# A change to a kernel

A Trainium2 kernel in raw Bass. Each change is traced through the code before it is run; then its result is given, and at the end why.

## The inputs

From the reference program:

~~~python
D_MODEL = 1024
BATCH = 1
SEQ = 512
DEPTH = 2
CHUNK = 64
N_MIXERS = 2
HEAD_SIZE = 64
N_HEADS = D_MODEL // HEAD_SIZE
D_FF = 4 * D_MODEL
CONV_WIDTH = 3
D_DECAY_LORA = 64
D_AAA_LORA = 64
D_MV_LORA = 32
D_GATE_LORA = 160
N_CONV_LAYERS = (DEPTH + 1) // 2
N_RWKV_LAYERS = DEPTH // 2
N_VRES = max(N_RWKV_LAYERS - 1, 0)
N_MOD = 6
NORM_EPS = 1e-6
GN_EPS = 64e-5
DEPTH_2 = 1
N_MEM = 256
RET_HEADS = 4
RET_DV = D_MODEL // 2 // RET_HEADS
RET_DK = RET_DV // 2
RET_QK_W = RET_HEADS * RET_DK
RET_V_W = RET_HEADS * RET_DV
DIFF_HEADS = 4
DIFF_DH = D_MODEL // 2 // DIFF_HEADS // 2
DIFF_DV = 2 * DIFF_DH
DIFF_QK_W = DIFF_HEADS * 2 * DIFF_DH
DIFF_V_W = DIFF_HEADS * DIFF_DV
MIX_W = RET_V_W + DIFF_V_W
IN_COLS = 2 * RET_QK_W + 2 * RET_V_W + 2 * DIFF_QK_W + DIFF_V_W
XATTN_HEADS = 4
XATTN_DH = D_MODEL // XATTN_HEADS
D_FF_2 = ((8 * D_MODEL // 3 + 127) // 128) * 128
RET_CHUNK = 128
Q_BLOCK = 128
ROPE_BASE = 10000.0
EPS = 1e-6
_drawn_inputs = setup_inputs
def setup_inputs(seed=0):
    out = dict(first_inputs(seed))
    for name, value in second_inputs(seed + 1).items():
        if name != "x":
            out[name + "_2"] = value
    return out
def setup_inputs(seed=0):
    import zlib
    import numpy as np
    out = dict(_drawn_inputs(seed))
    spreads = {}
    factors = {'rw_w1': 8.0,
     'rw_w2': 8.0,
     'rw_a0': 6.881,
     'rw_a1': 6.792,
     'rw_a2': 6.791,
     'rw_k_k': 2.892,
     'rw_ln_w': 6.559,
     'rw_ln_b': 8.0,
     'ffn1_norm_2': 6.202,
     'mix_norm_2': 3.218,
     'ret_out_norm_2': 8.0,
     'diff_lq1_2': 4.721,
     'diff_lk1_2': 8.0,
     'diff_out_norm_2': 25.355,
     'xattn_norm_2': 8.0,
     'mem_norm_2': 8.0,
     'ffn2_norm_2': 21.338,
     'final_norm_2': 8.016}
    for name, (base, spread) in spreads.items():
        noise = np.random.default_rng([zlib.crc32(name.encode()), seed]).standard_normal(out[name].shape)
        drawn = base * np.exp(spread * noise) if base else spread * noise
        out[name] = __import__('jax').numpy.asarray(drawn.astype(out[name].dtype))
    for name, factor in factors.items():
        out[name] = (out[name] * factor).astype(out[name].dtype)
    return out
~~~

## The kernel

This version passes the check below. Parts that the changes do not touch are left out, as marked.

~~~python
from contextlib import ExitStack
import math
from concourse import mybir
F32 = mybir.dt.float32
F32R = mybir.dt.float32r
U32 = mybir.dt.uint32
ALU = mybir.AluOpType
ACT = mybir.ActivationFunctionType
AX = mybir.AxisListType.X
MUL, ADD, SUB, MAXO = ALU.mult, ALU.add, ALU.subtract, ALU.max
VECS = ["g00", "g01", "g10", "g11", "final_g", "cw0", "cw1", "cw2",
        "mu0", "mu1", "mu2", "mu3", "mu4", "mu5", "w0", "a0", "k_k", "k_a", "r_k", "ln_w", "ln_b",
# ... lines 13 to 73 left out
    def up(self, sem, *events, by=1):
        self.count[sem] += by
        for e in events:
            self.value[e] = (self.sems[sem], self.count[sem])
        return self.sems[sem], by
    def at(self, *event):
        return self.value[event] if self.counted else (None, 0)
# ... lines 81 to 84 left out
    def wait_ge(self, sem, value):
        if self.eng is not None and self.passed.get(sem.name, 0) < value:
            self.passed[sem.name] = value
            self.eng.wait_ge(sem, value)
class Counted:
    def then_inc(self, sem, by):
        return self
# ... lines 92 to 96 left out
class Banks:
    def __init__(self):
        self.place = {}
        self.again()
    def again(self):
        self.turn = 0
        self.before = {}
        self.held = set()
    def take(self, key, hold=False):
        while self.turn in self.held:
            self.turn = (self.turn + 1) % 8
        b = self.turn
        self.turn = (b + 1) % 8
        if hold:
            self.held.add(b)
        earlier, self.before[b], self.place[key] = self.before.get(b), key, b
        return b, earlier
    def take_two(self, key, hold=False):
# ... lines 115 to 117 left out
        self.turn = (b + 2) % 8
        earlier = [self.before[i] for i in (b, b + 1) if i in self.before]
        self.before[b] = self.before[b + 1] = key
        self.place[key] = b
# ... lines 122 to 124 left out
    def release(self, key, n=1):
        for i in range(n):
            self.held.discard(self.place[key] + i)
# ... lines 128 to 134 left out
    at = [[] for _ in range(25)]
# ... lines 136 to 145 left out
    for hf, i in enumerate([10, 14]):
# ... lines 147 to 154 left out
def scan_order():
    rounds = [[] for _ in range(9 * 3 + 18 + 6)]
    for c in range(4):
        end = 9 * c + 18
        for u in range(2):
            for i, x in enumerate(["ls", "u", "state", "y"]):
                if not (c == 3 and u) and (c + u < 4 or x != "state"):
                    rounds[end + 4 * u + i].append(("through", c, u, x))
    for c in range(4):
        for i, x in enumerate(["pa", "px", "pk", "w"] + [x + str(lv) for lv in range(5) for x in "pqt"][:-1]):
            rounds[9 * c + i] += [("group", c, 0, x), ("group", c, 1, x)]
        for i, x in enumerate(["at", "kt"]):
            rounds[9 * c + (4 if c else 10) + i].append(("turned", c, x))
    for f in range(8):
        rounds[f // 3].append(("turn", f))
        rounds[f].append(("bonus", f, 0))
        rounds[f + 1].append(("bonus", f, 1))
        rounds[f + 2].append(("bonus", f, 2))
    for c in range(2):
        for i, x in enumerate(["squares", "sums", "root", "spread", "apply"]):
            rounds[9 * c + 26 + i].append(("norm", c, x))
    rounds[44].append(("gate_in",))
    rounds[46] += [("norm", 2, "squares"), ("gate_weights", 0)]
    rounds[48] += [("norm", 2, "sums"), ("norm", 2, "root")]
    out = [x for row in rounds for x in row]
    out += [("through", 3, 1, "ls"), ("gate_weights", 1), ("through", 3, 1, "u"), ("norm", 2, "spread"), ("gate", 0),
# ... lines 181 to 196 left out
    at = [[] for _ in range(30)]
# ... lines 198 to 225 left out
    at[18] = [("out", 0), ("out", 1)] + at[18] + [("out", 2)] + [("spread", "diff", hh) for hh in range(3)]
# ... lines 227 to 240 left out
    at = [[] for _ in range(20)]
# ... lines 242 to 260 left out
def build(nc, D, out):
    ctx = ExitStack()
    with ctx:
# ... lines 264 to 271 left out
        S = Signals({n: ctx.enter_context(nc.semaphore("s_" + n)) for n in names})
        B = Banks()
        ps = ctx.enter_context(nc.psum_tensor("ps", [128, 8, 512], F32))
# ... lines 275 to 277 left out
        ident = sb("ident", [128, 128])
        bones = sb("bones", [128, 128])
        cen = sb("cen", [128, 128])
# ... lines 281 to 288 left out
        fct = sb("fct", [128, 8, 8])
# ... lines 290 to 298 left out
        WK = RG + 40960
# ... lines 300 to 319 left out
        ML = [at_("M%df" % i, WK + 32800 + 32768 * i, [128, 8, 512]) for i in range(2)]
        MW = {n: at_("M" + n, WK + o, [128, 8, 512]) for n, o in (("d", 49184), ("a", 65568), ("g", 81952))}
        LR = at_("LR", WK + 16416, [128, 2, 8, 512])
        VY = at_("VY", WK + 49184, [128, 2, 8, 512])
        KVA = at_("KVA", WK + 81952, [128, 3, 8, 512])
# ... lines 325 to 345 left out
        L, R = LR[:, 0], LR[:, 1]
        K, V, A = KVA[:, 0], KVA[:, 1], KVA[:, 2]
        one = eps6[:, 0:1]
# ... lines 349 to 357 left out
        VT = VY[:, 0].rearrange("p a t -> p (a t)").rearrange("p (c n) -> p c n", c=4)
        YT = VY[:, 1]
# ... lines 360 to 362 left out
        ST = nb(18)
        Wkb = [nb(12, 1024), nb(10, 1024), nb(14, 1024)]
        U = sqa[:, 2:4].rearrange("p a t -> p (a t)")
# ... lines 366 to 370 left out
        bc = lambda m, n: m.rearrange("p (o t) -> p o t", o=1).to_broadcast([128, n, m.shape[1]])
        over = lambda m, n: m.rearrange("p (o q t) -> p o q t", o=1, q=1).to_broadcast([128, 2, n, m.shape[1]])
        mA, mR, m1 = [over(msk[:, 64 * i:64 * i + 64], 4) for i in (0, 1, 3)]
        mT = over(msk[:, 128:192], 8)
        id2 = bc(msk[:, 256:320], 8)
# ... lines 376 to 381 stand in the diff
        c64 = lambda x: x.rearrange("p (c t) -> p c t", t=64)
        by64 = lambda x: x.rearrange("p (n t) -> p n t", t=64)
        jf = lambda x: x.rearrange("p (j f t) -> p j f t", j=2, f=4)
        fj = lambda x: x.rearrange("p (f j t) -> p j f t", j=2, f=4)
        half = lambda u: slice(64 * u, 64 * u + 64)
# ... lines 387 to 411 left out
        def taken(*key):
            return ps[:, B.place[key]]
        def taken_two(*key):
            return ps[:, B.place[key]:B.place[key] + 2]
        def odd(x, n):
            return x.rearrange("p (n two b) -> p n two b", two=2, b=n)[:, :, 1]
        def pe_program(pe, on):
            def bank(*key, hold=False):
                b, earlier = B.take(key, hold)
                if earlier is not None:
                    on.wait_ge(*S.at("free", *earlier))
                return ps[:, b]
# ... lines 424 to 492 left out
            def turn(o, x, events, sem, cols=4):
                for j in range(cols):
                    t = pe.transpose(o[:, 128 * j:128 * j + 128], x(j), ident[:, :])
                t.then_inc(*S.up(sem, *events))
# ... lines 497 to 554 left out
            def ready(c, f):
# ... lines 556 to 558 left out
                on.wait_ge(*S.at("R", f))
            def pair_bank(part, c, hf, lv=0):
                return taken_two(part, c, lv) if hf else bank_two(part, c, lv)
            def group(c, hf, part):
                g = 2 * c + hf
                XT, TT, Pm, Mak = XTb[c % 2], TTb[g % 4], Pb[c % 2], Makb[g % 4]
                T = units(Tb[c % 3], hf)
                fs = [4 * hf + i for i in range(4)]
                tokens = lambda u: slice(128 * c + 64 * u, 128 * c + 64 * u + 64)
                if part in ("pa", "pk"):
                    o, x = bank_two(part, c, hf), A if part == "pa" else K
                    for i, f in enumerate(fs):
# ... lines 571 to 577 stand in the diff
                    o = pair_bank("px", c, hf)
                    for i, f in enumerate(fs):
# ... lines 580 to 600 stand in the diff
                    if part[0] == "p":
                        o = pair_bank("p", c, hf, lv)
                        on.wait_ge(*S.at("XT", c))
                        on.wait_ge(*S.at("T", c, hf, lv - 1))
# ... lines 605 to 613 stand in the diff
                    if part[0] == "q":
                        o = pair_bank("q", c, hf, lv)
                        on.wait_ge(*S.at("TT", c, hf, lv - 1))
                        on.wait_ge(*S.at("P", c, lv))
                        for i in range(4):
# ... lines 619 to 626 stand in the diff
                        turned(c, hf, lv)
            def tokens_first(c, part):
# ... lines 629 to 635 stand in the diff
                on.wait_ge(*S.at("T", c, hf, lv))
                turn(o, lambda i: T[:, 128 * i:128 * i + 128], [("full", "tt", c, hf, lv)], "mm_scan")
            def through(c, u, part):
# ... lines 639 to 706 stand in the diff
                if part == "sums":
                    o = bank("gsum", c)
                    on.wait_ge(*S.at("gsq", c))
                    for f in range(8):
                        t = pe.matmul(o[:, 2 * f:2 * f + 2], gsq[:, f], bones[:, 0:128:64], start=True, stop=True)
                    t.then_inc(*S.up("mm_scan", ("full", "gsum", c)))
                if part == "spread":
                    o = taken_two("gn", c) if c == 3 else bank_two("gn", c)
                    on.wait_ge(*S.at("grec", c))
                    for f in range(8):
                        for p in range(2):
                            n = 16 * c + 2 * f + p
                            t = pe.matmul(o[half(p), f // 4, 128 * (f % 4):128 * (f % 4) + 128], ur[:, n:n + 1].to_broadcast([128, 64]),
                                          ident[:, :], start=True, stop=True)
                    t.then_inc(*S.up("mm_scan", ("full", "gn", c)))
                    if c == 3:
                        B.release(("gn", c), 2)
            def gate_out(m):
# ... lines 725 to 728 left out
                for k in range(2):
                    on.wait_ge(*S.at("lo", u + k))
                    on.wait_ge(*S.at("ghlo", k))
                    s, w = SLOT[u + k], slice(128 * m, 128 * m + 128)
# ... lines 733 to 736 left out
            for x in SCAN:
                if x[0] == "norm":
                    group_norm(*x[1:])
                if x[0] == "gate":
                    gate_out(x[1])
                if x[0] == "turned":
                    tokens_first(*x[1:])
                if x[0] == "turn":
# ... lines 745 to 752 stand in the diff
                    on.wait_ge(*S.at("bn", f))
                    o = bank("bonus", f)
                    pe.matmul(o, bones[:, :], sqt[f % 2], start=True, stop=True).then_inc(*S.up("mm_scan", ("full", "bonus", f)))
                if x[0] == "group":
                    group(*x[1:])
                if x[0] == "through":
                    through(*x[1:])
            for m in range(8):
                B.release(("gw2", m))
# ... lines 762 to 789 left out
            def attend(what, *x):
# ... lines 791 to 808 left out
                if what == "read":
                    n = x[0]
                    hh, q = ITEMS[n]
                    if q == 0:
                        bank("o", "ret", hh, hold=True)
                        on.wait_ge(*S.at("vt", 4 + hh))
# ... lines 815 to 937 left out
        def act_program(act, on):
# ... lines 939 to 1063 left out
            def mix_first(t):
# ... lines 1065 to 1069 left out
                dst = ML[i][:, f] if t // 8 in (0, 4) else MW[i][:, f]
# ... lines 1071 to 1098 left out
            def value(m):
                on.wait_ge(*S.at("full", "wv", m))
                act.activation(V[:, m], taken("wv", m), ACT.Copy).then_inc(*S.up("a_evac", ("V", m), ("free", "wv", m)))
# ... lines 1102 to 1112 left out
            act.activation(T64[half(0)], taken("da1", 0)[half(0)], ACT.Tanh).then_inc(*S.up("a_evac", ("inner", 0)))
# ... lines 1114 to 1121 left out
            for m in range(8):
# ... lines 1123 to 1126 left out
                act.activation(A[:, m], taken("aw2", m), ACT.Sigmoid, bias=vc("a0", m)).then_inc(*S.up("a_evac", ("A", m), ("free", "aw2", m)))
            dense("gb1", gated(1), lambda i: key_steps("gb1"))
            def keys(i):
                for what, f in KEYS[i]:
                    if what == "mix":
                        mix_high(f)
                    if what == "ex":
                        on.wait_ge(*S.at("used", LAST["gb1"]))
                        on.wait_ge(*S.at("lc2", f))
                        act.activation(K[:, f], X[:, f], ACT.Exp, scale=-SC).then_inc(*S.up("a_mix", ("ex", f)))
# ... lines 1137 to 1139 left out
                        on.wait_ge(*S.at("A", f))
                        act.activation(kab, A[:, f], ACT.Identity, scale=vc("k_a", f), bias=oka[:, f:f + 1]).then_inc(*S.up("a_mix", ("kab", f)))
                    if what == "key":
                        on.wait_ge(*S.at("full", "wk", f))
                        on.wait_ge(*S.at("mixb", 47))
                        act.activation(H8[:, f], taken("wk", f), ACT.Identity, scale=vc("k_k", f)).then_inc(*S.up("a_mix", ("kk", f)))
# ... lines 1146 to 1149 left out
                    if what == "lead":
                        on.wait_ge(*S.at("used", LAST["wk"]))
                        on.wait_ge(*S.at("fc", f))
                        on.wait_ge(*S.at("ex", f))
                        act.activation(c64(L[:, f])[:, :, 1:64], c64(X[:, f])[:, :, 0:63], ACT.Exp, scale=SC).then_inc(*S.up("a_mix", ("l1", f)))
                        act.activation(L[:, f, 0:512:64], lmid[:, f, :], ACT.Exp, scale=-SC).then_inc(*S.up("a_mix", ("l0", f)))
# ... lines 1156 to 1161 left out
            dense("wk", None, keys)
            dense("wr", None, lambda i: keys(i + 12))
            on.wait_ge(*S.at("fct"))
            act.activation(fct[:, :, :], fct[:, :, :], ACT.Exp, scale=SC).then_inc(*S.up("a_mix", ("fce",)))
            def moved(dst, src, *key, event):
                on.wait_ge(*S.at("full", *key))
                act.activation(dst, src, ACT.Copy).then_inc(*S.up("a_scan", event, ("free", *key)))
# ... lines 1169 to 1177 stand in the diff
                    moved(TTb[g % 4], taken("tt", c, hf, lv), "tt", c, hf, lv, event=("TT", c, hf, lv))
            def tokens_first(c, part):
                x = A if part == "at" else K
                on.wait_ge(*S.at("bn", 7))
                for hf in range(2):
                    moved(x[:, 4 * hf:4 * hf + 4, 128 * c:128 * c + 128], q4(taken(part, c, hf)), part, c, hf,
                          event=("turned", part, c, hf))
            def through(c, u, part):
                cc = 2 * c + u
# ... lines 1187 to 1198 stand in the diff
                        on.wait_ge(*S.at("full", "gsum", c - 1))
                    else:
                        on.wait_ge(*S.at("full", "bonus", 7))
                    on.wait_ge(*S.at("Y", c, 1))
                    act.activation(gsq, pair(c), ACT.Square).then_inc(*S.up("a_scan", ("gsq", c)))
                if part == "root":
                    on.wait_ge(*S.at("full", "gsum", c))
                    act.activation(ur[:, 16 * c:16 * c + 16], taken("gsum", c)[:, 0:16], ACT.Sqrt, scale=1.0 / 64,
                                   bias=eps6[:, 1:2]).then_inc(*S.up("a_scan", ("gr", c), ("free", "gsum", c)))
            for x in SCAN:
                if x[0] == "norm":
                    group_norm(*x[1:])
                if x == ("gate_in",):
                    on.wait_ge(*S.at("Y", 2, 1))
                    for j in range(2):
                        on.wait_ge(*S.at("gk", j))
                        act.activation(GHs[:, 0, j], GH[:, j], ACT.Copy).then_inc(*S.up("a_scan", ("ghhi", j)))
                if x[0] == "gate_weights":
                    ahead(HALT - 2 + x[1], len(WANT))
                if x[0] == "turned":
                    tokens_first(*x[1:])
                if x[0] == "bonus" and x[2] == 2:
                    f = x[1]
                    on.wait_ge(*S.at("V2", f))
                    act.activation(V[:, f], V[:, f], ACT.Identity, bias=vc("ln_b", f)).then_inc(*S.up("a_scan", ("V3", f)))
                if x[0] == "turn":
                    f = x[1]
                    moved(VT[:, :, 128 * f:128 * f + 128], taken("vt", f).rearrange("p (c n) -> p c n", c=4), "vt", f, event=("VT", f))
                if x[0] == "group":
                    group(*x[1:])
                if x[0] == "through":
                    through(*x[1:])
            ahead(FIRST["w_o"] - 2, len(WANT))
            for m in range(8):
                if m in (2, 4):
                    ahead(FIRST["w_o"] - 2 + m // 2, len(WANT))
                on.wait_ge(*S.at("og", m))
                act.activation(MX[0][0][:, m], YT[:, m], ACT.Copy).then_inc(*S.up("a_in", ("oghi", m)))
# ... lines 1237 to 1248 left out
            def ffn(n, tag):
                waiting = []
                def finish():
                    j = waiting.pop(0)
                    on.wait_ge(*S.at("h3", n, j))
                    act.activation(HID[:, 0, j], pr[2 * (j % 4) + 1], ACT.Copy).then_inc(*S.up("a_in", ("hhi", n, j)))
# ... lines 1255 to 1269 left out
            def attend(what, *x):
                if what == "vt":
                    k = x[0]
                    dst, c = (rvT, k - 4) if k < 8 else (dvT, k - 20)
                    on.wait_ge(*S.at("full", "turned", k))
                    act.activation(dst[:, :, 128 * c:128 * c + 128], q4(taken("turned", k)),
                                   ACT.Copy).then_inc(*S.up("a_attn", ("vt", k), ("free", "turned", k)))
# ... lines 1277 to 1279 left out
                if what == "store":
# ... lines 1281 to 1287 left out
                    act.activation(so(*x), taken("o", *x), ACT.Copy).then_inc(*S.up("a_attn", ("stored", *x), ("free", "o", *x)))
                if what == "dscore":
# ... lines 1290 to 1293 left out
                    elif n < 2:
                        on.wait_ge(*S.at("vt", 5 + 2 * n))
# ... lines 1296 to 1413 left out
        def dve_program(dve, on):
# ... lines 1415 to 1661 left out
            def keys(i):
                for what, f in KEYS[i]:
# ... lines 1664 to 1676 left out
                    if what == "factor":
# ... lines 1678 to 1681 left out
                        dve.tensor_tensor(K[:, f], K[:, f], kab, MUL).then_inc(*S.up("v_mix", ("K0", f)))
                    if what == "key":
                        on.wait_ge(*S.at("kk", f))
                        on.wait_ge(*S.at("K0", f))
                        dve.tensor_tensor(K[:, f], K[:, f], taken("wk", f), MUL).then_inc(*S.up("v_mix", ("K2", f), ("free", "wk", f)))
# ... lines 1687 to 1690 left out
                            dve.tensor_scalar(u, taken("sums", f)[:, 0:32], 1e-24, None, MAXO).then_inc(*S.up("v_mix", ("mx", f), ("free", "sums", f)))
# ... lines 1692 to 1701 left out
            def receptance(m):
                on.wait_ge(*S.at("full", "wr", m))
                on.wait_ge(*S.at("e", m))
                dve.tensor_tensor(R[:, m], taken("wr", m), X[:, m], MUL).then_inc(*S.up("v_mix", ("R", m), ("free", "wr", m)))
# ... lines 1706 to 1708 left out
            dve.tensor_tensor(fct[:, :, 0:7], fct[:, :, 0:7], lmid[:, :, 1:8], ADD).then_inc(*S.up("v_mix", ("fct",)))
            def group(c, hf, part):
                g = 2 * c + hf
                T, Pm, XT = units(Tb[c % 3], hf), Pb[c % 2], XTb[c % 2]
                if part in ("pa", "pk"):
# ... lines 1714 to 1716 left out
                    if part == "pa":
                        on.wait_ge(*S.at("R", 7))
                        dve.tensor_tensor(fj(T), near, m1, MUL).then_inc(*S.up("v_scan", ("T0", c, hf)))
                        dve.tensor_tensor(jf(units(Mbrb[c % 3], hf)), far, mR, MUL).then_inc(*S.up("v_scan", ("br", c, hf), ("free", "pa", c, hf)))
                        on.wait_ge(*S.at("T0", c, hf))
                        dve.tensor_tensor(by64(T), by64(T), id2, ADD).then_inc(*S.up("v_scan", ("T", c, hf, -1)))
                    else:
                        dve.tensor_tensor(jf(Makb[g % 4]), near, mA, MUL).then_inc(*S.up("v_scan", ("Mak", c, hf)))
                        dve.tensor_tensor(jf(units(Mkrb[c % 3], hf)), far, mR, MUL).then_inc(*S.up("v_scan", ("Mkr", c, hf), ("free", "pk", c, hf)))
                if part == "px" and hf:
                    on.wait_ge(*S.at("full", "px", c))
                    o = taken_two("px", c, 0).rearrange("p q (f t) -> p q f t", t=64)
                    dve.tensor_tensor(XT.rearrange("p (q f t) -> p q f t", q=2, t=64), o, mT, MUL).then_inc(
                        *S.up("v_scan", ("XT", c), ("free", "px", c, 0)))
                if part[0] == "p" and part[1:].isdigit() and hf:
                    lv = int(part[1:])
                    on.wait_ge(*S.at("full", "p", c, lv))
                    o = taken_two("p", c, lv)[:, :, 0:256].rearrange("p u (f t) -> p u f t", t=32)
                    dve.tensor_tensor(Pm.rearrange("p (u f t) -> p u f t", u=2, t=32), o, mP(lv),
                                      MUL).then_inc(*S.up("v_scan", ("P", c, lv), ("free", "p", c, lv)))
                if part[0] == "q" and hf:
                    lv = int(part[1:])
                    n = 2 << lv
                    x = Tb[c % 3].rearrange("p (f j m two b) -> p j f m two b", f=8, j=2, two=2, b=n)[:, :, :, :, 1]
                    on.wait_ge(*S.at("full", "q", c, lv))
                    o = taken_two("q", c, lv)[:, :, 0:256].rearrange("p j (f m b) -> p j f m b", f=8, b=n)
                    dve.tensor_tensor(x[:, 0], x[:, 0], o[:, 0], ADD).then_inc(*S.up("v_scan", ("half", c, lv)))
                    dve.tensor_tensor(x[:, 1], x[:, 1], o[:, 1], ADD).then_inc(
                        *S.up("v_scan", ("T", c, 0, lv), ("T", c, 1, lv), ("free", "q", c, lv)))
            def through(c, u, part):
                cc = 2 * c + u
# ... lines 1748 to 1761 stand in the diff
                    if cc:
                        on.wait_ge(*S.at("ys", cc))
                        dve.tensor_tensor(yv, yv, by64(taken("yu", cc)), ADD).then_inc(*S.up("v_scan", ("Y", c, u), ("free", "yu", cc)))
# ... lines 1765 to 1779 stand in the diff
                    on.wait_ge(*S.at("gr", c))
                    dve.reciprocal(u, u).then_inc(*S.up("v_scan", ("grec", c)))
                if part == "apply":
                    on.wait_ge(*S.at("full", "gn", c))
                    x = pair(c)
                    dve.tensor_tensor(x, x, taken_two("gn", c).rearrange("p a (f t) -> p (a f) t", t=128), MUL).then_inc(
                        *S.up("v_scan", ("gx", c), ("free", "gn", c)))
                    on.wait_ge(*S.at("gx", c))
                    w = vc("ln_w", 0, 8).rearrange("p (f o) -> p f o", o=1).to_broadcast([128, 8, 128])
                    dve.tensor_tensor(x, x, w, MUL).then_inc(*S.up("v_scan", ("gw", c)))
                    on.wait_ge(*S.at("gw", c))
                    on.wait_ge(*S.at("V3", 7))
                    dve.tensor_tensor(x, x, V[:, :, 128 * c:128 * c + 128], ADD).then_inc(*S.up("v_scan", ("o", c)))
            for x in SCAN:
                if x[0] == "norm":
                    group_norm(*x[1:])
                if x == ("gate_in",):
                    for j in range(2):
                        on.wait_ge(*S.at("ghhi", j))
                        dve.tensor_tensor(GHs[:, 1, j], GH[:, j], GHs[:, 0, j].bitcast(F32), SUB).then_inc(*S.up("v_scan", ("ghlo", j)))
                if x[0] == "gate_weights":
                    ahead(HALT - 2 + x[1], len(WANT))
                if x[0] == "bonus":
                    f = x[1]
                    if x[2] == 0:
                        on.wait_ge(*S.at("R", f))
                        on.wait_ge(*S.at("K2", f))
                        if f >= 2:
                            on.wait_ge(*S.at("full", "bonus", f - 2))
                        dve.scalar_tensor_tensor(out=sqt[f % 2], in0=R[:, f], scalar=vc("r_k", f), in1=K[:, f], op0=MUL,
                                                 op1=MUL).then_inc(*S.up("v_scan", ("bn", f)))
                    if x[2] == 2:
                        on.wait_ge(*S.at("full", "bonus", f))
                        on.wait_ge(*S.at("full", "vt", f))
                        dve.tensor_tensor(V[:, f], V[:, f], taken("bonus", f), MUL).then_inc(*S.up("v_scan", ("V2", f), ("free", "bonus", f)))
                if x[0] == "group":
                    group(*x[1:])
                if x[0] == "through":
                    through(*x[1:])
            ahead(FIRST["w_o"] - 2, len(WANT))
            for m in range(8):
# ... lines 1821 to 1824 left out
                dve.tensor_tensor(YT[:, m], YT[:, m], taken("gw2", m), MUL).then_inc(*S.up("v_evac", ("og", m), ("free", "gw2", m)))
                if m % 2 == 0:
                    on.wait_ge(*S.at("oghi", m))
                    dve.tensor_tensor(MX[0][1][:, m], YT[:, m], MX[0][0][:, m].bitcast(F32), SUB).then_inc(*S.up("v_in", ("oglo", m)))
# ... lines 1829 to 2138 left out
def kernel(**inp):
# ... lines 2140 to 2144 left out
    def blocks(w, m=128):
        K, N = w.shape
# ... lines 2147 to 2166 left out
    def kpieces(w, per=8):
        K, N = w.shape
        return w.reshape(K // 128, 128, N // (128 * per), 128 * per).transpose(2, 0, 1, 3)
    def woven(*ws):
        K = ws[0].shape[0]
# ... lines 2172 to 2247 left out
~~~

## The check

Each version is built for the chip and then run in the instruction-level simulator with its race detector on. The run must end, and the outputs must be finite and agree with the reference within bounds. A version can fail by a data race, a semaphore race, a deadlock, NaN or inf, wrong values, a read of memory that it has not written, or a refusal by the build. The simulator fills memory that was never written with NaN and refuses most reads of bytes that still belong to an earlier tile.

## Change 1, to the kernel above

~~~diff
--- before.py
+++ after.py
@@ -376,6 +376,7 @@
         mP = lambda lv: over(msk[:, 320 + 32 * lv:352 + 32 * lv], 8)
         q4 = lambda x: x.rearrange("p (j t) -> p j t", j=4)
         q2 = lambda x: x.rearrange("p (j t) -> p j t", j=2)
+        home = lambda p, u: slice(64 * (p ^ u), 64 * (p ^ u) + 64)
         units = lambda x, hf: x[:, 512 * hf:512 * hf + 512]
         gsq = sqa[:, 0:2].rearrange("p a (f t) -> p (a f) t", t=128)
         pair = lambda c: YT[:, :, 128 * c:128 * c + 128]
@@ -571,7 +572,7 @@
                         ready(c, f)
                         for u in range(2):
                             for p in range(2):
-                                t = pe.matmul(o[half(u), p, 128 * i:128 * i + 128], x[half(p), f, tokens(u)], LR[half(p), :, f, tokens(u)],
+                                t = pe.matmul(o[home(p, u), u, 128 * i:128 * i + 128], x[half(p), f, tokens(u)], LR[half(p), :, f, tokens(u)],
                                               start=True, stop=True)
                     t.then_inc(*S.up("mm_scan", ("full", part, c, hf)))
                 elif part == "px":
@@ -580,21 +581,20 @@
                         for u in range(2):
                             for p in range(2):
                                 n = 256 * hf + 64 * i
-                                t = pe.matmul(o[half(u), p, n:n + 64], L[half(p), f, tokens(u)], A[half(p), f, tokens(u)],
+                                t = pe.matmul(o[home(p, u), u, n:n + 64], L[half(p), f, tokens(u)], A[half(p), f, tokens(u)],
                                               start=True, stop=True)
                     if hf:
                         t.then_inc(*S.up("mm_scan", ("full", "px", c)))
                 elif part == "w":
-                    o = [bank("w", c, hf, 0), bank("w", c, hf, 1)]
+                    o = bank("w", c, hf)
                     on.wait_ge(*S.at("Mak", c, hf))
                     for i, f in enumerate(fs):
                         on.wait_ge(*S.at("VT", f))
-                        for p in range(2):
-                            for u in range(2):
-                                n = 256 * p + 64 * i
-                                t = pe.matmul(o[u][half(u), n:n + 64], Mak[half(u), n:n + 64], VT[half(u), c, 128 * f + 64 * p:128 * f + 64 * p + 64],
-                                              start=True, stop=True)
-                    t.then_inc(*S.up("mm_scan", ("full", "w", c, hf, 0), ("full", "w", c, hf, 1)))
+                        for u in range(2):
+                            for p in range(2):
+                                n, h, v = 256 * u + 64 * i, home(p, u), 128 * f + 64 * u
+                                t = pe.matmul(o[h, n:n + 64], Mak[h, n:n + 64], VT[h, c, v:v + 64], start=True, stop=True)
+                    t.then_inc(*S.up("mm_scan", ("full", "w", c, hf)))
                     turned(c, hf, -1)
                 else:
                     lv = int(part[1:])
@@ -605,9 +605,9 @@
                         for i in range(4):
                             for p in range(2):
                                 for u in range(2):
-                                    n, m = 512 * p + 256 * hf + 64 * i, 128 * i + 64 * p
+                                    n, m, h = 512 * u + 256 * hf + 64 * i, 128 * i + 64 * u, home(p, u)
                                     at = 128 * hf + 32 * i
-                                    t = pe.matmul(o[half(p), u, at:at + 32], XT[half(u), n:n + 64], odd(T[half(u), m:m + 64], 2 << lv),
+                                    t = pe.matmul(o[half(u), p, at:at + 32], XT[h, n:n + 64], odd(T[h, m:m + 64], 2 << lv),
                                                   start=True, stop=True)
                         if hf:
                             t.then_inc(*S.up("mm_scan", ("full", "p", c, lv)))
@@ -619,8 +619,9 @@
                             for u in range(2):
                                 for p in range(2):
                                     at = 128 * hf + 32 * i
-                                    t = pe.matmul(o[half(u), p, at:at + 32], TT[half(p), 128 * i + 64 * u:128 * i + 64 * u + 64],
-                                                  Pm[half(p), 256 * u + at:256 * u + at + 32], start=True, stop=True)
+                                    n = 128 * i + 64 * (p ^ u)
+                                    t = pe.matmul(o[home(p, u), u, at:at + 32], TT[half(u), n:n + 64],
+                                                  Pm[half(u), 256 * p + at:256 * p + at + 32], start=True, stop=True)
                         if hf:
                             t.then_inc(*S.up("mm_scan", ("full", "q", c, lv)))
                     if part[0] == "t":
@@ -629,7 +630,13 @@
                 x = A if part == "at" else K
                 for hf in range(2):
                     o = bank(part, c, hf)
-                    turn(o, lambda j: x[:, 4 * hf + j, 128 * c:128 * c + 128], [("full", part, c, hf)], "mm_scan")
+                    for i in range(4):
+                        for u in range(2):
+                            for p in range(2):
+                                n, tokens = 128 * i + 64 * u, slice(128 * c + 64 * u, 128 * c + 64 * u + 64)
+                                t = pe.matmul(o[home(p, u), n:n + 64], x[half(p), 4 * hf + i, tokens], ident[half(p), half(p)],
+                                              start=True, stop=True)
+                    t.then_inc(*S.up("mm_scan", ("full", part, c, hf)))
             def turned(c, hf, lv):
                 T = units(Tb[c % 3], hf)
                 o = bank("tt", c, hf, lv)
@@ -639,68 +646,60 @@
                 cc = 2 * c + u
                 cs = slice(128 * c + 64 * u, 128 * c + 64 * u + 64)
                 T, Mbr, Mkr, Wk = Tb[c % 3], Mbrb[c % 3], Mkrb[c % 3], Wkb[c % 3]
-                place = lambda f, p: 512 * (f // 4) + 256 * p + 64 * (f % 4)
+                heads = lambda hf: [(4 * hf + i, i, p) for i in range(4) for p in range(2)]
+                own = slice(128 * c + 64 * u, 128 * c + 64 * u + 64)
                 if part == "ls" and cc:
-                    o = [bank("ls", cc, 0), bank("ls", cc, 1)]
-                    on.wait_ge(*S.at("S", cc - 1))
-                    for f in range(8):
-                        for p in range(2):
-                            t = pe.matmul(o[p][half(u), 64 * f:64 * f + 64], L[half(p), f, cs], ST[half(p), 64 * f:64 * f + 64],
+                    for hf in range(2):
+                        o = bank("ls", cc, hf)
+                        on.wait_ge(*S.at("S", cc - 1, hf))
+                        for f, i, p in heads(hf):
+                            t = pe.matmul(o[home(p, u), 64 * i:64 * i + 64], L[half(p), f, cs], ST[half(p), 64 * f:64 * f + 64],
                                           start=True, stop=True)
-                    t.then_inc(*S.up("mm_scan", ("full", "ls", cc, 0), ("full", "ls", cc, 1)))
-                    o = [bank("ys", cc, 0), bank("ys", cc, 1)]
-                    for f in range(8):
-                        for p in range(2):
-                            t = pe.matmul(o[p][half(p), 64 * f:64 * f + 64], ST[half(p), 64 * f:64 * f + 64], R[half(p), f, cs],
+                        t.then_inc(*S.up("mm_scan", ("full", "ls", cc, hf)))
+                    o = bank("ys", cc)
+                    for hf in range(2):
+                        for f, i, p in heads(hf):
+                            t = pe.matmul(o[half(p), 64 * f:64 * f + 64], ST[half(p), 64 * f:64 * f + 64], R[half(p), f, cs],
                                           start=True, stop=True)
                     t.then_inc(*S.up("mm_scan", ("full", "ys", cc)))
                 if part == "u":
-                    for p in range(2):
-                        o = bank("u", cc, p)
-                        for hf in range(2):
-                            on.wait_ge(*S.at("w", c, hf, u))
-                            on.wait_ge(*S.at("T", c, hf, 4))
-                        if cc:
-                            on.wait_ge(*S.at("wk", cc, p))
-                        for f in range(8):
-                            n = 128 * f + 64 * p
-                            t = pe.matmul(o[half(u), 64 * f:64 * f + 64], T[half(u), n:n + 64],
-                                          Wk[half(u), 512 * p + 64 * f:512 * p + 64 * f + 64], start=True, stop=True)
-                        t.then_inc(*S.up("mm_scan", ("full", "u", cc, p)))
-                    if cc < 7:
-                        o = bank("state", cc, hold=True)
-                        for hf in range(2):
-                            on.wait_ge(*S.at("turned", "at", c, hf))
-                            on.wait_ge(*S.at("turned", "kt", c, hf))
-                        for f in range(8):
-                            for p in range(2):
-                                n, v = slice(128 * c + 64 * p, 128 * c + 64 * p + 64), 128 * f + 64 * p
-                                pe.matmul(o[half(p), 64 * f:64 * f + 64], K[half(u), f, n], VT[half(u), c, v:v + 64], start=f == 0, stop=False)
+                    for hf in range(2):
+                        o = bank("u", cc, hf)
+                        on.wait_ge(*S.at("T", c, hf, 4))
+                        on.wait_ge(*(S.at("wk", cc, hf) if cc else S.at("w", c, hf)))
+                        for f, i, p in heads(hf):
+                            h, n = home(p, u), 128 * f + 64 * u
+                            t = pe.matmul(o[h, 64 * i:64 * i + 64], T[h, n:n + 64], Wk[h, 512 * u + 64 * f:512 * u + 64 * f + 64],
+                                          start=True, stop=True)
+                        t.then_inc(*S.up("mm_scan", ("full", "u", cc, hf)))
+                    for hf in range(2 if cc < 7 else 0):
+                        o = bank("state", cc, hf, hold=True)
+                        on.wait_ge(*S.at("turned", "at", c, hf))
+                        on.wait_ge(*S.at("turned", "kt", c, hf))
+                        for f, i, p in heads(hf):
+                            h, v = home(p, u), 128 * f + 64 * u
+                            pe.matmul(o[half(p), 64 * i:64 * i + 64], K[h, f, own], VT[h, c, v:v + 64], start=i == 0, stop=False)
                     o = bank("yu", cc, hold=True)
-                    for f in range(8):
-                        for p in range(2):
-                            n, v = place(f, p), 128 * f + 64 * p
-                            pe.matmul(o[half(p), 64 * f:64 * f + 64], VT[half(u), c, v:v + 64], Mkr[half(u), n:n + 64], start=f == 0, stop=False)
+                    for hf in range(2):
+                        for f, i, p in heads(hf):
+                            h, n, v = home(p, u), 512 * hf + 256 * u + 64 * i, 128 * f + 64 * u
+                            pe.matmul(o[half(p), 64 * f:64 * f + 64], VT[h, c, v:v + 64], Mkr[h, n:n + 64], start=f == 0, stop=False)
                 if part == "state":
-                    o = taken("state", cc)
-                    for p in range(2):
-                        on.wait_ge(*S.at("U", cc, p))
-                    for f in range(8):
-                        for p in range(2):
-                            n = slice(128 * c + 64 * p, 128 * c + 64 * p + 64)
-                            t = pe.matmul(o[half(p), 64 * f:64 * f + 64], A[half(u), f, n], U[half(u), 512 * p + 64 * f:512 * p + 64 * f + 64],
-                                          start=False, stop=f == 7)
-                    t.then_inc(*S.up("mm_scan", ("full", "state", cc)))
-                    B.release(("state", cc))
+                    for hf in range(2):
+                        o = taken("state", cc, hf)
+                        on.wait_ge(*S.at("U", cc, hf))
+                        for f, i, p in heads(hf):
+                            h, n = home(p, u), 512 * u + 64 * f
+                            t = pe.matmul(o[half(p), 64 * i:64 * i + 64], A[h, f, own], U[h, n:n + 64], start=False, stop=i == 3)
+                        t.then_inc(*S.up("mm_scan", ("full", "state", cc, hf)))
+                        B.release(("state", cc, hf))
                 if part == "y":
                     o = taken("yu", cc)
-                    for p in range(2):
-                        on.wait_ge(*S.at("U", cc, p))
-                    for f in range(8):
-                        for p in range(2):
-                            n = place(f, p)
-                            t = pe.matmul(o[half(p), 64 * f:64 * f + 64], U[half(u), 512 * p + 64 * f:512 * p + 64 * f + 64], Mbr[half(u), n:n + 64],
-                                          start=False, stop=f == 7)
+                    for hf in range(2):
+                        on.wait_ge(*S.at("U", cc, hf))
+                        for f, i, p in heads(hf):
+                            h, n, m = home(p, u), 512 * hf + 256 * u + 64 * i, 512 * u + 64 * f
+                            t = pe.matmul(o[half(p), 64 * f:64 * f + 64], U[h, m:m + 64], Mbr[h, n:n + 64], start=False, stop=f == 7)
                     t.then_inc(*S.up("mm_scan", ("full", "yu", cc)))
                     B.release(("yu", cc))
             def group_norm(c, part):
@@ -745,8 +744,10 @@
                     f = x[1]
                     o = bank("vt", f)
                     on.wait_ge(*S.at("V", f))
-                    for j in range(4):
-                        t = pe.matmul(o[:, 128 * j:128 * j + 128], V[:, f, 128 * j:128 * j + 128], cen[:, :], start=True, stop=True)
+                    for cc in range(8):
+                        for p in range(2):
+                            t = pe.matmul(o[home(p, cc % 2), 64 * cc:64 * cc + 64], V[half(p), f, 64 * cc:64 * cc + 64], cen[half(p), half(p)],
+                                          start=True, stop=True)
                     t.then_inc(*S.up("mm_scan", ("full", "vt", f)))
                 if x[0] == "bonus" and x[2] == 1:
                     f = x[1]
@@ -1169,9 +1170,8 @@
             def group(c, hf, part):
                 g = 2 * c + hf
                 if part == "w":
-                    for u in range(2):
-                        dst = Wkb[c % 3][half(u)].rearrange("p (q n) -> p q n", q=2)[:, :, 256 * hf:256 * hf + 256]
-                        moved(dst, q2(taken("w", c, hf, u)[half(u)]), "w", c, hf, u, event=("w", c, hf, u))
+                    dst = q2(Wkb[c % 3])[:, :, 256 * hf:256 * hf + 256]
+                    moved(dst, q2(taken("w", c, hf)), "w", c, hf, event=("w", c, hf))
                     moved(TTb[g % 4], taken("tt", c, hf, -1), "tt", c, hf, -1, event=("TT", c, hf, -1))
                 elif part[0] == "t":
                     lv = int(part[1:])
@@ -1187,12 +1187,11 @@
                 if part == "u":
                     if cc == 0:
                         on.wait_ge(*S.at("fce"))
-                    moved(U[half(u), 0:512], taken("u", cc, 0)[half(u)], "u", cc, 0, event=("U", cc, 0))
+                    moved(U[:, 512 * u:512 * u + 256], taken("u", cc, 0)[:, 0:256], "u", cc, 0, event=("U", cc, 0))
                 if part == "ls" and cc:
                     on.wait_ge(*S.at("full", "ys", cc))
-                    for p in range(2):
-                        act.activation(YT[half(p), :, 64 * cc:64 * cc + 64], by64(taken("ys", cc, p)[half(p)]),
-                                       ACT.Copy).then_inc(*S.up("a_scan", ("ys", cc), ("free", "ys", cc, p)))
+                    act.activation(YT[:, :, 64 * cc:64 * cc + 64], by64(taken("ys", cc)),
+                                   ACT.Copy).then_inc(*S.up("a_scan", ("ys", cc), ("free", "ys", cc)))
             def group_norm(c, part):
                 if part == "squares":
                     if c:
@@ -1748,14 +1747,15 @@
                 Wk = Wkb[c % 3]
                 if part == "ls" and cc:
                     for hf in range(2):
-                        on.wait_ge(*S.at("w", c, hf, u))
-                    for p in range(2):
-                        on.wait_ge(*S.at("full", "ls", cc, p))
-                        dst = Wk[half(u), 512 * p:512 * p + 512]
-                        dve.tensor_tensor(dst, dst, taken("ls", cc, p)[half(u)], ADD).then_inc(*S.up("v_scan", ("wk", cc, p), ("free", "ls", cc, p)))
+                        on.wait_ge(*S.at("w", c, hf))
+                        on.wait_ge(*S.at("full", "ls", cc, hf))
+                        dst = Wk[:, 512 * u + 256 * hf:512 * u + 256 * hf + 256]
+                        dve.tensor_tensor(dst, dst, taken("ls", cc, hf)[:, 0:256], ADD).then_inc(
+                            *S.up("v_scan", ("wk", cc, hf), ("free", "ls", cc, hf)))
                 if part == "u":
                     on.wait_ge(*S.at("full", "u", cc, 1))
-                    dve.tensor_copy(U[half(u), 512:1024], taken("u", cc, 1)[half(u)]).then_inc(*S.up("v_scan", ("U", cc, 1), ("free", "u", cc, 1)))
+                    dve.tensor_copy(U[:, 512 * u + 256:512 * u + 512], taken("u", cc, 1)[:, 0:256]).then_inc(
+                        *S.up("v_scan", ("U", cc, 1), ("free", "u", cc, 1)))
                 if part == "y":
                     on.wait_ge(*S.at("full", "yu", cc))
                     yv = YT[:, :, 64 * cc:64 * cc + 64]
@@ -1765,15 +1765,18 @@
                     else:
                         dve.tensor_copy(yv, by64(taken("yu", cc))).then_inc(*S.up("v_scan", ("Y", c, u), ("free", "yu", cc)))
                 if part == "state":
-                    fb = fct[:, :, cc:cc + 1].to_broadcast([128, 8, 64])
-                    on.wait_ge(*S.at("full", "state", cc))
                     on.wait_ge(*S.at("fce"))
-                    if cc:
-                        dve.tensor_tensor(ST, ST, taken("state", cc), ADD).then_inc(*S.up("v_scan", ("S0", cc), ("free", "state", cc)))
-                        on.wait_ge(*S.at("S0", cc))
-                        dve.tensor_tensor(by64(ST), by64(ST), fb, MUL).then_inc(*S.up("v_scan", ("S", cc)))
-                    else:
-                        dve.tensor_tensor(by64(ST), by64(taken("state", cc)), fb, MUL).then_inc(*S.up("v_scan", ("S", cc), ("free", "state", cc)))
+                    for hf in range(2):
+                        fb = fct[:, 4 * hf:4 * hf + 4, cc:cc + 1].to_broadcast([128, 4, 64])
+                        x = ST[:, 256 * hf:256 * hf + 256]
+                        o = taken("state", cc, hf)[:, 0:256]
+                        on.wait_ge(*S.at("full", "state", cc, hf))
+                        if cc:
+                            dve.tensor_tensor(x, x, o, ADD).then_inc(*S.up("v_scan", ("S0", cc, hf), ("free", "state", cc, hf)))
+                            on.wait_ge(*S.at("S0", cc, hf))
+                            dve.tensor_tensor(by64(x), by64(x), fb, MUL).then_inc(*S.up("v_scan", ("S", cc, hf)))
+                        else:
+                            dve.tensor_tensor(by64(x), by64(o), fb, MUL).then_inc(*S.up("v_scan", ("S", cc, hf), ("free", "state", cc, hf)))
             def group_norm(c, part):
                 if part == "root":
                     u = ur[:, 16 * c:16 * c + 16]
~~~

### Trace

1. The hunks, in diff order.
 - `home(p, u)`: 64-partition half p^u.
 - pa/pk and px: output goes from `o[half(u), p]` to `o[home(p, u), u]`.
 - `w`: two banks become one, key ("w",c,hf).
 - p and q: indices of XT, T, TT, Pm and outputs.
 - `tokens_first`: 128-wide transposes become 64-wide matmuls by `ident`.
 - `through` on the PE: ls per hf, ys in one bank, u per hf, state in two held banks, yu held.
 - "turn": V by 64-blocks of `cen`.
 - ACT: evacuation of w, u, ys.
 - DVE: wk, U, S per hf.

2. Layout of T and Mak. Head (f,p), chunk u now sits on half p^u with u as the column block. `fj(T)` puts bank j at column 128i+64j, so T is at 128f+64u. `jf(...)` puts Mak at 256u+64i of its own tile, and Mkr, Mbr at 512hf+256u+64i. For f=5, p=1, u=0: hf=1, i=1, partitions 64–127, T column 640, Mkr column 576. The `u` read `T[h, n:n + 64]` has n=128·5=640, and yu has n=512+0+64=576. Both agree. The lines that form `near` and `far` are left out, but they are unchanged and only split a bank pair. The masks are broadcast over banks and blocks. They already served both partition halves for both chunks.

3. The level loop. px gives XT at 512u+256hf+64i on half p^u. `p` reads `XT[h, n:n + 64]` with that n, and T at 128i+64u on the same h, so the contraction halves match. Its output is `o[half(u), p, at]`, so Pm has partitions half(u), columns 256p+at. TT is T's 128-column block transposed: row half is T's column block u, column block is T's partition half p^u. `q` reads `TT[half(u), 128 * i + 64 * (p ^ u)]` and `Pm[half(u), 256 * p + at ...]`, and writes `o[home(p, u), u, at]`. DVE adds bank j into T's block j, now u. For p=u=1: TT rows 64–127, columns 128i..+63, output on half 0 in bank 1, the home of that T block. Closed.

4. VT, K and A. `vt` column 64cc becomes c=cc//2, offset 64(cc%2), so VT[h, c, 128f+64u]. Trip cc=5, p=0: half 1, column 320, hence c=2, offset 64. `w` and state read v=128f+64u. The old product used all of `cen`, the new one only its two diagonal blocks. Its build is left out; its use before per-head normalization agrees with a block form. The `ident` diagonal block is a 64-identity, so lhsT=x yields x transposed in tokens; `q4` stores it at columns 128c+64u, which `own` reads. ACT stores only after ("full",part,c,hf), placed on the last matmul.

5. Wk, U, S. ACT's `q2(Wkb...)[:, :, 256hf...]` fills Wk at 512u+256hf+64i from bank columns 256u+64i. All 512 columns on both halves are written by the 16 matmuls of one hf. The ls banks fill only 0..255, and DVE reads `[:, 0:256]`. U is written at 512u..+255 by ACT and 512u+256..+511 by DVE; state and y read 512u+64f after the matching ("U",cc,hf). Is the dropped wait on "w" for cc>0 missed? DVE's wk waits `S.at("w", c, hf)` before its add, and PE waits wk. For cc=0 PE waits w directly. Closed by that alternative.

6. Accumulation. State has `start=i == 0` for each p: p=0 clears quadrants 0–1, p=1 quadrants 2–3. Columns i=1..3 find clear bits and overwrite, and the A·U part adds with `start=False`. The Trainium skill's PSUM page gives just this rule, per bank and written quadrants. yu starts at f=0 and runs f 0..7 in the same way.

7. Row tiles sharing a bank: is this a collision? In ys, state, yu, w, ls and u, p=0 and p=1 use different row halves and one bank. For a fixed bank and output half, though, p^u (or p) fixes the row half: ls at u=1 sends row 0 to half 1 and row 1 to half 0. Bank×quadrant never sees two row tiles. The PSUM page reports collisions measured for different row tiles in one bank × quadrant, while quoting a vendor sentence that forbids the whole bank. That leaves some risk, but the measured condition is not met. In `p`, bank p and half u have the single row half p^u; in `q`, bank u has only row half u.

8. Bank rotation. Can the extra state bank make PE wait on a bank freed only later? Row 27 ends with the gsum take at b. Row 28 takes u0, u1, state0, state1, yu at b+1..b+5, then p2 and px take two each. One of these pairs may land on b, and PE then waits for ACT's root. ACT has nothing to do in p2 or px, so it reaches `part == "root"` after U(2,0), whose product is already issued. No cycle. Row 37 is alike, with p2 as the pair. Bonus banks live over rows 1–9, where w takes fewer banks than before; row 9 takes two tt and two pairs, at most offset 7 with one skip.

9. Held banks: state0, state1, yu are three neighbours, released in rows "state" and "y" before the next `u`. Five others remain and contain an adjacent pair. The tail with gates and ("gn",3) is partly left out, but (3,1) takes no state bank there. `range(2 if cc < 7 else 0)` agrees with the schedule, which omits state for c+u=4.

10. Event names. Keys ("w",c,hf), ("ys",cc), ("ls",cc,hf), ("state",cc,hf) each have a matching ("free", ...). ("S",cc-1,hf) is produced by both DVE branches, for cc 0..6. The ys bank reads all of ST after both S waits.

11. Reuse. U columns of cc are rewritten after ("full","u",cc,·), issued behind y of cc-2. The TensorE page states that matmuls complete in program order. ST is updated after full state, behind ls and ys reads. DVE now writes part of `sqa[:, 2]` at cc=0; its earlier users' lines are left out, but PE's u follows ACT's a_scan w events and DVE's own T events, later than the key phase. Wkb[0] is rewritten for c=3 behind full w(3). Closed.

12. New operands: 64-row fp32 tiles at partition 0 or 64, outputs at 0 or 64, VectorE with one PSUM input. All are legal.

13. No fault was found. The riskiest access is two row tiles writing one bank, as in `o[half(p), 64 * f:64 * f + 64]` for ys; the distinct quadrants from `home` and `half(p)` close it. Next is the unseen tail of the bank rotation. The forecast is a pass.

Verdict before the run: it passes the check (chance of passing: 79 in 100).

### Result

The version failed with a data race.

~~~text
PsumBankConflict: PSUM bank conflict (core 0): PE WRITE(ps) and the earlier PE WRITE(ps) both use PSUM bank 6, partitions 64-95, and nothing orders them: the earlier instruction is PE instruction #3106 and engine PE is only synchronized with PE instructions through #3072. PSUM collision: two Tensor Engine matmuls from different row tiles (stationary operands at SBUF partitions 64 and 0, tiling mode 64x64) write the same PSUM bank quadrant (partitions 64-127 and 64-127) without ordering. The PE array runs different row tiles of one tiling mode concurrently; on trn2 this is NRT error 1004 (PSUM_COLLISION) at 4 or more fp32 columns per matmul and silently wrong sums at 1-2 columns.
Prior Instruction I-3759 :  PE Matmult out=[dt.float32@ps_set+265216:[[4096, 64], [1, 64]]] in=[dt.float32@cen_set+8256:[[128, 64], [1, 64]], dt.float32@KVA_74_set+790528:[[12288, 64], [1, 64]]] start_tensor_calc=True stop_tensor_calc=True tile_size=(64, 64) tile_position=(64, 64) 
Current Instruction I-3760 :  PE Matmult out=[dt.float32@ps_set+265280:[[4096, 64], [1, 64]]] in=[dt.float32@cen_set:[[128, 64], [1, 64]], dt.float32@KVA_74_set+4160:[[12288, 64], [1, 64]]] start_tensor_calc=True stop_tensor_calc=True tile_size=(64, 64) tile_position=(0, 64) 
~~~

## Trying a fix

The current matmul has row tile 0 and the prior one row tile 64; both write bank 6 from partition 64. The prior output offset, 265216 = 64*4096 + 6*512, is column 0: the `turn` product with f=0, cc=0, p=1. The current one, 265280, is column 64: cc=1, p=0. `home(p, cc % 2)` flips with cc inside one bank, so each half receives both row tiles. The new 64-row `vt` loop set this off. The PE `tokens_first` has the same slip, with u=0 and u=1 in one bank; other printed products fix u per bank or contract on a fixed half. A repair can order the two parities or give them separate banks. A PE wait on its own completion between them does so, leaving the bank rotation and the stores alone.

~~~diff
--- before.py
+++ after.py
@@ -631,11 +631,13 @@
                 for hf in range(2):
                     o = bank(part, c, hf)
-                    for i in range(4):
-                        for u in range(2):
+                    for u in range(2):
+                        for i in range(4):
                             for p in range(2):
                                 n, tokens = 128 * i + 64 * u, slice(128 * c + 64 * u, 128 * c + 64 * u + 64)
                                 t = pe.matmul(o[home(p, u), n:n + 64], x[half(p), 4 * hf + i, tokens], ident[half(p), half(p)],
                                               start=True, stop=True)
-                    t.then_inc(*S.up("mm_scan", ("full", part, c, hf)))
+                        t.then_inc(*S.up("mm_scan", ("full" if u else "even", part, c, hf)))
+                        if u == 0:
+                            on.wait_ge(*S.at("even", part, c, hf))
             def turned(c, hf, lv):
                 T = units(Tb[c % 3], hf)
@@ -745,9 +747,12 @@
                     o = bank("vt", f)
                     on.wait_ge(*S.at("V", f))
-                    for cc in range(8):
-                        for p in range(2):
-                            t = pe.matmul(o[home(p, cc % 2), 64 * cc:64 * cc + 64], V[half(p), f, 64 * cc:64 * cc + 64], cen[half(p), half(p)],
-                                          start=True, stop=True)
-                    t.then_inc(*S.up("mm_scan", ("full", "vt", f)))
+                    for u in range(2):
+                        for n in range(64 * u, 512, 128):
+                            for p in range(2):
+                                t = pe.matmul(o[home(p, u), n:n + 64], V[half(p), f, n:n + 64], cen[half(p), half(p)],
+                                              start=True, stop=True)
+                        t.then_inc(*S.up("mm_scan", ("full" if u else "even", "vt", f)))
+                        if u == 0:
+                            on.wait_ge(*S.at("even", "vt", f))
                 if x[0] == "bonus" and x[2] == 1:
                     f = x[1]
~~~

Within each parity a bank half sees one row tile, and the second parity starts only after the last matmul of the first has completed, with the earlier ones before it. The wait names an increment already issued by PE, so it cannot deadlock. It adds 8 increments for `vt` and 16 for `at` and `kt`, which `S.up` counts. The remaining risk is a fault hidden so far: the left-out tail of the bank rotation, `cen` off its diagonal blocks, or the masks. Chance of passing: 77 in 100.

The patched version passed the check.

The report and the pass together bear out that the two parities of `vt` needed order; the patched version was not run on a chip. The wait cures the fault and gives up the overlap of the two parities. The `tokens_first` hunk was not tested alone.

"other printed products fix u per bank or contract on a fixed half" is false for `p`: `o[half(u), p, at:at + 32]` has both u in bank p and contracts on p^u, fixed only for each output half. It is false for `w` too: its one bank holds both u, and it contracts on `home(p, u)`, which is the output half itself. Neither product feeds an output half of a bank from two row halves, so neither needs the wait.

## Why change 1 failed

The deciding rule is in the PSUM page: different row tiles of one tiling mode in one bank × quadrant collide when nothing orders them, and disjoint columns do not help. Matmuls that start and complete in order still overlap. Before the change, `turn` and `tokens_first` contracted over all 128 rows, so no second row tile existed.

On trn2 this is an error too: the page measures error 1004 at four or more fp32 columns, and here there are 64. Two row tiles still share a bank in different quadrants, which a quoted vendor sentence forbids; the simulator pass does not settle that.

The trace in hindsight. Step 7 asked the right question but tested only ys, state, yu, w, ls, u, `p` and `q`, yet wrote "Bank×quadrant never sees two row tiles". It left out the two loops where one bank holds both values of u and both of p while the row half is p alone: "turn" and `tokens_first`. It also left out pa, pk and px, which are sound because each bank there holds one u. Its argument holds because u is fixed within a bank (ls, ys, u, state, yu, `q`), because p is (`p`), or because the operands sit on the same half as the output (`w`).

Step 4 did visit these lines, but not for their row tiles. Its own trip, cc=5, p=0, put half 1 at column 320 from row tile 0. The trip just before, cc=4, p=1, puts half 1 at column 256 from row tile 64. Writing the row half beside the output half for these two trips shows the collision.

Step 13 then took `home` as a line that closes the risk. In these loops `home` causes it, since it swaps halves as u alternates inside one bank. The patched version keeps that swap and puts a wait on PE's own completion between the two values of u.

To carry over. When 128-row matmuls are split into 64-row tiles, list for every bank, over all loop indices that share it, the pair (operand row half, output half). An output half of one bank fed by two row halves with nothing ordering them is a PSUM collision, even at disjoint columns.
